# A change to a kernel

A Trainium2 kernel in Tile. Each change is traced through the code before it is run; then its result is given, and at the end why.

## The inputs

From the reference program:

~~~python
D_MODEL = 1024
BATCH = 1
SEQ = 1024
DEPTH = 1
EPS = 1e-6
POOL_WINDOWS = (2, 4, 8, 16)
N_POOL_GROUPS = len(POOL_WINDOWS)
POOL_WIDTH = D_MODEL // 2
POOL_GC = POOL_WIDTH // N_POOL_GROUPS
HEAD_DIM = 64
N_Q_HEADS = (D_MODEL // 2) // HEAD_DIM
N_KV_HEADS = 2
GROUP = N_Q_HEADS // N_KV_HEADS
ATTN_WIDTH = N_Q_HEADS * HEAD_DIM
KV_WIDTH = N_KV_HEADS * HEAD_DIM
WINDOW = 128
BLOCK = 128
NEG_INF = -1e30
ROPE_THETA = 500000.0
ROT_DIM = HEAD_DIM // 4
N_BRANCHES = 2
GATE_WIDTH = N_BRANCHES * D_MODEL
IN_SPLITS = (POOL_WIDTH, POOL_WIDTH + ATTN_WIDTH, POOL_WIDTH + ATTN_WIDTH + KV_WIDTH,
             POOL_WIDTH + ATTN_WIDTH + 2 * KV_WIDTH)
IN_WIDTH = POOL_WIDTH + ATTN_WIDTH + 2 * KV_WIDTH + GATE_WIDTH
D_FF = 4 * D_MODEL
kernel_name = "hybrid_pool_swa_sink_gated_block"
_drawn_inputs = setup_inputs
def setup_inputs(seed: int = 0) -> dict:
    key = jax.random.key(seed)
    ks = jax.random.split(key, 16)
    nrm = jax.random.normal
    f32 = jnp.float32
    def gain(k):
        return 1.0 + 0.1 * nrm(k, (DEPTH, D_MODEL), f32)
    return {
        "x": nrm(ks[0], (BATCH, SEQ, D_MODEL), f32),
        "g_mix_pre": gain(ks[1]),
        "w_in": nrm(ks[2], (DEPTH, D_MODEL, IN_WIDTH), f32) * D_MODEL ** -0.5,
        "b_in": 0.02 * nrm(ks[3], (DEPTH, IN_WIDTH), f32),
        "w_pool": nrm(ks[4], (DEPTH, N_POOL_GROUPS, POOL_GC, POOL_GC), f32) * POOL_GC ** -0.5,
        "pool_scale": 1.0 + 0.1 * nrm(ks[5], (DEPTH, POOL_WIDTH), f32),
        "attn_sinks": 0.5 * nrm(ks[6], (DEPTH, N_Q_HEADS), f32),
        "w_branch_pool": nrm(ks[7], (DEPTH, POOL_WIDTH, D_MODEL), f32) * POOL_WIDTH ** -0.5,
        "w_branch_attn": nrm(ks[8], (DEPTH, ATTN_WIDTH, D_MODEL), f32) * ATTN_WIDTH ** -0.5,
        "w_out": nrm(ks[9], (DEPTH, D_MODEL, D_MODEL), f32) * D_MODEL ** -0.5,
        "g_mix_post": gain(ks[10]),
        "g_mlp_pre": gain(ks[11]),
        "w_up": nrm(ks[12], (DEPTH, D_MODEL, D_FF), f32) * D_MODEL ** -0.5,
        "w_down": nrm(ks[13], (DEPTH, D_FF, D_MODEL), f32) * D_FF ** -0.5,
        "g_mlp_post": gain(ks[14]),
    }
def setup_inputs(seed=0):
    import zlib
    import numpy as np
    out = dict(_drawn_inputs(seed))
    spreads = {}
    factors = {'b_in': 3.3, 'attn_sinks': 8.0}
    for name, (base, spread) in spreads.items():
        noise = np.random.default_rng([zlib.crc32(name.encode()), seed]).standard_normal(out[name].shape)
        drawn = base * np.exp(spread * noise) if base else spread * noise
        out[name] = __import__('jax').numpy.asarray(drawn.astype(out[name].dtype))
    for name, factor in factors.items():
        out[name] = (out[name] * factor).astype(out[name].dtype)
    return out
~~~

## The kernel

This version passes the check below. Parts that the changes do not touch are left out, as marked.

~~~python
import numpy as np
from contextlib import ExitStack, nullcontext
import concourse.bass as bass
import concourse.tile as tile
from concourse import mybir
from concourse._compat import with_exitstack
F32 = mybir.dt.float32
F32R = mybir.dt.float32r
AF = mybir.ActivationFunctionType
ALU = mybir.AluOpType
AX = mybir.AxisListType
P = 128
S = 1024
D = 1024
NT = S // P
# ... lines 16 to 19 left out
NH = 8
# ... lines 21 to 27 left out
C_ID = 0
C_MASK = C_ID + P
C_CNT = C_MASK + 2 * P
C_N = C_CNT + 16
V_G = 0
V_BU = V_G + 8
V_BG = V_BU + 4
# ... lines 35 to 41 stand in the diff
    nc = tc.nc
    act, dve, pool, pe = nc.scalar, nc.vector, nc.gpsimd, nc.tensor
    cp = ctx.enter_context(tc.tile_pool(name="cp", bufs=1))
    bcp = ctx.enter_context(tc.tile_pool(name="bcp", bufs=2))
    st = ctx.enter_context(tc.tile_pool(name="st", bufs=3))
    wp = ctx.enter_context(tc.tile_pool(name="wp", bufs=6))
    sp = ctx.enter_context(tc.tile_pool(name="sp", bufs=3))
    psa_pool = tc.tile_pool(name="psa", bufs=1, space=bass.MemoryType.PSUM)
    psum = {"pool": psa_pool.__enter__(), "bufs": {"sc": 2, "mm": 4}}
    z_dram, y_dram, u_dram, s_dram = (spill[i:j] for i, j in ((0, 16), (16, 20), (20, 24), (24, 28)))
    cnt = [0]
    def nm(s):
        cnt[0] += 1
        return f"{s}_{cnt[0]}"
    def stage(shape):
        return st.tile([P] + shape, F32, tag="st", name=nm("st"))
# ... lines 58 to 61 left out
    ga_ = ctx.enter_context(tc.tile_pool(name="ga", bufs=6))
    ap_pool = tc.tile_pool(name="ap", bufs=1)
    ap_ = ap_pool.__enter__()
    def at(tag, bufs, shape, dt=F32):
        return ap_.tile([P] + shape, dt, tag=tag, name=nm(tag), bufs=bufs)
    def bank(tag, shape=None):
        return psum["pool"].tile([P] + (shape or [512]), F32, tag=tag, name=nm(tag), bufs=psum["bufs"][tag])
    def small(n=8, tag="sm"):
        return sp.tile([P, n], F32, tag=tag, name=nm(tag))
# ... lines 71 to 74 left out
    def split(hi, lo, src, eng=dve, first=None):
        if first is None:
            act.copy(hi, src)
# ... lines 78 to 80 left out
    def rsqrt(out_r, sums, n):
        s = small()
        act.activation(s[:, :n], sums, AF.Sqrt, scale=1.0 / D, bias=eps)
        ms = small()
        dve.tensor_scalar(ms[:, :n], sums, 1.0 / D, EPS, ALU.mult, ALU.add)
        r = small()
        dve.reciprocal(r[:, :n], s[:, :n])
        t = small()
        if n == 1:
            dve.scalar_tensor_tensor(t[:, :1], r[:, :1], r[:, :1], ms[:, :1], ALU.mult, ALU.mult)
        else:
            dve.tensor_tensor(t[:, :n], r[:, :n], r[:, :n], ALU.mult)
            dve.tensor_tensor(t[:, :n], t[:, :n], ms[:, :n], ALU.mult)
        dve.tensor_scalar(t[:, :n], t[:, :n], -0.5, 1.5, ALU.mult, ALU.add)
        dve.tensor_tensor(out_r, r[:, :n], t[:, :n], ALU.mult)
    ROOT_D = D ** -0.5
    def rsqrt_sum(out_r, a, b, n=1):
        s = small()
        ms = small()
        if n == 1:
            act.activation(s[:, :1], a, AF.Sqrt, bias=b)
            dve.tensor_tensor(ms[:, :1], a, b, ALU.add)
        else:
            dve.tensor_tensor(ms[:, :n], a, b, ALU.add)
            act.activation(s[:, :n], ms[:, :n], AF.Sqrt)
        r = small()
        dve.reciprocal(r[:, :n], s[:, :n])
        t = small()
        if n == 1:
            dve.scalar_tensor_tensor(t[:, :1], r[:, :1], r[:, :1], ms[:, :1], ALU.mult, ALU.mult)
        else:
            dve.tensor_tensor(t[:, :n], r[:, :n], r[:, :n], ALU.mult)
            dve.tensor_tensor(t[:, :n], t[:, :n], ms[:, :n], ALU.mult)
        dve.tensor_scalar(t[:, :n], t[:, :n], -0.5, 1.5, ALU.mult, ALU.add)
        dve.tensor_tensor(out_r, r[:, :n], t[:, :n], ALU.mult)
    cst = cp.tile([P, C_N], F32, name="cst")
    vec = cp.tile([P, V_N], F32, name="vec")
    snk = cp.tile([P, NH], F32, name="snk")
    nsnk = cp.tile([P, NH], F32, name="nsnk")
    r1 = cp.tile([P, NT], F32, name="r1")
# ... lines 121 to 127 left out
    warm = small(1, "warm")
    act.activation(warm, eps, AF.Identity)
    ident = cst[:, C_ID:C_ID + P]
    from_prev = cst[:, C_MASK:C_MASK + P].bitcast(mybir.dt.uint32)
    own_t = cst[:, C_MASK + P:C_MASK + 2 * P]
    neg = pad[:, :1]
    def bcast(src, n):
        t = bcp.tile([P, 1024], F32, tag="bc", name=nm("bc"))
        nc.sync.dma_start(t[:, :n], src.unsqueeze(0).broadcast_to([P, n]))
# ... lines 137 to 143 left out
    def mm_in(f, th, k, a=0, b=512):
        for j, (wh, xh) in enumerate(PASSES):
            pe.matmul(b_in[f, th][:, a:b], w_in_of(f, k, wh), xs_[k][th][:, xh, a:b],
                      start=k == 0 and j == 0 and a == 0, stop=k == NK - 1 and j == 2)
    b_in = {}
    for f in (0, 2):
        t = bank("sc", [2, 512])
        b_in[f, 0], b_in[f + 1, 0] = t[:, 0, :], t[:, 1, :]
    bz = bank("mm")
    for f in (4, 5):
        b_in[f, 0] = bank("mm")
    for j in range(9):
        pe.matmul(bz, zeros[:, :P], zeros, start=j == 0, stop=j == 8)
    def scaled(k, th, xs, a=0, b=512):
        t, gk = xs_[k][th], vec[:, V_G + k:V_G + k + 1]
        act.activation(t[:, 0, a:b], xs[:, a:b], AF.Identity, scale=gk)
        dve.scalar_tensor_tensor(t[:, 1, a:b], xs[:, a:b], gk, f32(t[:, 0, a:b]), ALU.mult, ALU.subtract)
    ssq = sp.tile([P, NT], F32, name="ssq", bufs=1)
    def square_row(n, t):
        nc.sync.dma_start(t, x[n])
# ... lines 164 to 176 stand in the diff
        nc.sync.dma_start(tables[th][:NR], rot[th])
    with tc.manual_schedule(engines={mybir.EngineType.PE}):
        for k in range(NK):
            if k % 2 == 0:
                xs = at("s4", 4, [S])
                wkv.append(ga_.tile([P, 2, 2, 256], F32R, tag="ga", name=nm("wkv")))
            xk = xs[:, k % 2 * 512:(k % 2 + 1) * 512]
            ws = stage([768]) if k else ws_first
            if k == 0:
                nc.sync.dma_start(vec, vecs)
# ... lines 187 to 192 left out
            xs_.append([xp.tile([P, 2, 512], F32R, tag="x", name=nm("x")) for _ in range(2)])
            q = wslot([2, 512]) if k < 6 else ga_.tile([P, 2, 512], F32R, tag="ga", name=nm("wq"))
            kv = wkv[-1]
            wq.append(q)
# ... lines 197 to 204 left out
            if k == 0:
                for a in (0, 256):
                    for f in range(4):
                        mm_in(f, 0, k, a, a + 256)
            elif k < 6:
                for f in range(4):
                    mm_in(f, 0, k)
# ... lines 212 to 223 stand in the diff
                xs = flat(yy.tile([P, 2, 512], F32, tag="y", name=nm("xs")))
# ... lines 225 to 232 stand in the diff
        a, b = pre[h] = stage([2, 2, 256]), stage([2, 2, 256])
        for t, c in ((a, 0), (b, 2)):
            for i in range(2):
                nc.sync.dma_start(t[:, i].rearrange("p m (k n) -> p m k n", n=P),
                                  w_ba[4 * h + i:4 * h + i + 3:2, :, c:c + 2, :].rearrange("m p k n -> p m k n"))
    def presum(h):
        (a11, a21), (a12, a22) = ([flat(t[:, i]) for i in range(2)] for t in pre[h])
        if h in summed:
            dve.tensor_tensor(a11, a22, a11, ALU.subtract)
            dve.tensor_tensor(a12, a12, a11, ALU.subtract)
            presum_store(h)
        else:
            dve.tensor_tensor(a22, a21, a22, ALU.add)
            dve.tensor_tensor(a21, a11, a21, ALU.subtract)
            summed.add(h)
# ... lines 248 to 251 left out
            nc.sync.dma_start(s_dram[2 * h:2 * h + 2, :, 256 * j:256 * j + 256].rearrange("m p c -> p m c"), t)
    presum_load(0)
    khi = at("khi", 1, [S], F32R)
    klo = at("klo", 1, [S], F32R)
# ... lines 256 to 275 stand in the diff
        turned[th] = [at("s4", 4, [2, 512])[:NR] for _ in range(2)]
        for i, o in enumerate(turned[th]):
            eng.tensor_tensor(o, t, tab[:NR, i, :].unsqueeze(1).broadcast_to([NR, 2, 512]), ALU.mult)
# ... lines 279 to 283 left out
    def rows_in(q, th, dst, m):
        for i, a, b, to in MOVES:
            q.dma_start(dst[to:to + b - a], raw_r[th][16 * m + a:16 * m + b, i, :])
    def keys_rest(q, th):
        t = raw_k[th] = at("s4", 4, [2, 512])[:, 0, :]
# ... lines 289 to 295 stand in the diff
    def split_v(src, tag, bufs):
        t = at(tag, bufs, [6, HD], F32R)
        pool.memset(f32(t[:, ::5, :]), 0.0)
        split(t[:, 1::3, :], t[:, 2:4, :], src, pool, pool)
        return flat(t)
    def split_q(n):
        qt = qts[n] = at("qt", 2, [2, 512], F32R)
        for i, src in enumerate(raw_q[n // 4]):
            hi, lo = (qt[:, h, i * 256:(i + 1) * 256].rearrange("p (m k) -> p m k", k=P) for h in range(2))
            split(hi, lo, src[:, :, n % 4 * P:(n % 4 + 1) * P])
    def post_v(n):
        b = bank("mm")
        t = tv[:, n * P:(n + 1) * P]
        pe.transpose(b[:, :P], t, ident)
        act.copy(t, b[:, :P])
        vf, old = (tv[:, i * P:(i + 1) * P].rearrange("p (h d) -> p h d", d=HD) for i in (n, max(n - 1, 0)))
        vs[n] = split_v(vf, "v", 4)
        if n:
            dv = at("df", 1, [2, HD])
            pool.tensor_tensor(dv, vf, old, ALU.subtract)
            dvs[n] = split_v(dv, "dv", 3)
    scores = {}
    SCALE = HD ** -0.5
    def wide(ap):
        return ap.unsqueeze(1).unsqueeze(1).broadcast_to([P, 2, 2, P])
# ... lines 321 to 323 left out
    def score(n, g):
# ... lines 325 to 327 left out
        if g == 0:
            scores[n] = at("s8", 3, [2, 4, P])
        s4 = scores[n][:, :, 2 * g:2 * g + 2, :]
        sb = bank("sc", [2, 2, 256])
        for i in range(2):
            m = 2 * g + i
            for j, (qx, kx) in enumerate(((0, klo), (1, khi), (0, khi))):
                for kv in range(2):
                    r = slice(kv * HD, (kv + 1) * HD)
                    pe.matmul(sb[:, kv, i, :nk], qt[r, qx, m * P:(m + 1) * P], kx[r, k0:k0 + nk],
                              start=j == 0, stop=j == 2)
        act.copy(s4, sb[:, :, :, nk - P:nk])
        prev[n, g] = s4, sb[:, :, :, :P] if n else wide(neg)
    prev, soft = {}, {}
    def score_prev(n, g):
        s4, other = prev.pop((n, g))
        dve.copy_predicated(s4, wide(from_prev), other)
    def softmax_max(n):
        s8 = scores[n].rearrange("p a b k -> p (a b) k")
        nmx, es, den = (sp.tile([P, NH], F32, tag=t, name=nm(t)) for t in ("nmx", "es", "den"))
        dve.tensor_reduce(nmx, s8, AX.X, ALU.max)
        dve.scalar_tensor_tensor(nmx, nmx, -SCALE, nsnk, ALU.mult, ALU.min)
        dve.tensor_tensor(es, snk, nmx, ALU.add)
        soft[n] = s8, nmx, es, den
    def softmax_exp(n, heads):
        s8, nmx, es, den = soft[n]
        if heads[0] == 0:
            act.activation(es, es, AF.Exp)
        for h in heads:
            act.activation(s8[:, h], s8[:, h], AF.Exp, scale=SCALE, bias=nmx[:, h:h + 1], accum_out=den[:, h:h + 1])
    def softmax_scale(n):
        s8, nmx, es, den = soft.pop(n)
        dve.tensor_tensor(den, den, es, ALU.add)
        dve.reciprocal(den, den)
        dve.tensor_tensor(s8, s8, den.unsqueeze(2).broadcast_to([P, NH, P]), ALU.mult)
    probs = {}
    def attend_t(n):
        s8 = scores.pop(n)
        pt = [at("s4", 4, [NH, P], F32R) for _ in range(2)]
        bs = bank("sc", [2, 4, P])
        for kv in range(2):
            for m in range(4):
                pe.transpose(bs[:, kv, m], s8[:, kv, m], ident)
        split(*(flat(t) for t in pt), bs.rearrange("p a b k -> p (a b k)"))
        probs[n] = pt, None
    def attend_own(n):
        if n:
            pt = probs[n][0]
            pc = [at("s4", 4, [NH, P], F32R) for _ in range(2)]
            for t, s in zip(pc, pt):
                dve.tensor_tensor(t, f32(s), own_t.unsqueeze(1).broadcast_to([P, NH, P]), ALU.mult)
            probs[n] = pt, pc
    WINDOW = ((HD, 0), (3 * HD, 4 * HD))
    def attend_v(n):
# ... lines 382 to 390 left out
        act.copy(flat(yt), flat(yb))
# ... lines 392 to 418 left out
    class Pairs:
# ... lines 420 to 472 left out
        def mm(self, b, p, i, kts=range(4), after=False):
# ... lines 474 to 479 left out
        def m1(self, p, b, f=None, chain=None):
# ... lines 481 to 483 left out
            if chain is None:
                act.copy(self.f0[p][:, 512:], b)
            else:
                self.start(p, chain, b)
        def start(self, p, b, src=None):
            act.copy(b, self.f0[p][:, 512:] if src is None else src)
            self.chain[p] = b
        def m6(self, p):
            b = self.chain[p]
            self.mm(b, p, 6, after=True)
            act.copy(self.f0[p][:, 512:], b)
# ... lines 495 to 497 left out
        def m7(self, p, f1):
            b = self.chain[p]
            self.mm(b, p, 7, after=True)
            self.copied = act.copy(f1[:, 512:], b)
# ... lines 502 to 551 left out
    def half(p, i):
        if i == 1:
            gt.f0[p] = ga_.tile([P, S], F32, tag="ga", name=nm("f0"))
        f, b = gt.f0[p], bank("mm")
        for kt in range(4):
            gt.mm(b, p, i, (kt,))
            if kt == 1:
                for th in range(2):
                    if hurry[0]:
                        due[th].append(lambda th=th: flush(between[th]))
# ... lines 562 to 564 left out
        act.copy(f[:, 512:] if i == 1 else f[:, :512], b)
        if i == 2:
            nc.sync.dma_start(f_spill(p), gt.f0.pop(p))
    def load_wb(gi):
        ws = stage([D])
        nc.sync.dma_start(ws, w_bp[gi])
        sc = vec[:, V_PS + gi:V_PS + gi + 1]
        def high():
            wb[gi] = wslot([D]), wslot([D])
            act.activation(wb[gi][0], ws, AF.Identity, scale=sc)
# ... lines 575 to 577 left out
    def wb_mm(gi):
        whi, wlo = wb[gi]
        t = ga_.tile([P, D], F32, tag="ga", name=nm("wt"))
        bs = [bank("mm") for _ in range(2)]
        for dj, b in enumerate(bs):
            if dj:
                yield 3 * 0.227
            for j, (ph, w) in enumerate(((0, whi), (1, whi), (0, wlo))):
                pe.matmul(b, wpts[0][:, ph, gi, :], w[:, dj * 512:(dj + 1) * 512], start=j == 0, stop=j == 2)
        for dj, b in enumerate(bs):
            act.copy(t[:, dj * 512:(dj + 1) * 512], b)
# ... lines 589 to 592 left out
    def f_spill(p):
        return u_dram[2 * p - 16] if p > 7 else z_dram[2 * p]
    def others():
        for f in (4, 5, 0, 1, 2, 3):
            b_in[f, 1] = bank("mm")
            for k in range(NK):
                mm_in(f, 1, k)
# ... lines 600 to 602 left out
                if k == NK - 1:
                    close_in(f, 1)
                    if f == 5:
                        keys_rest(nc.sync, 1)
                        turn(1, pool)
                        turn_end(1, pool)
# ... lines 609 to 615 stand in the diff
            if f == 2:
                gt.load(2 * spilled[0])
                between[0].append(lambda: gt.operand(spilled[0], 1))
# ... lines 619 to 624 stand in the diff
            between[0].append(lambda j=j: gt.operand(*steps[j + 3]))
            if i == 1:
                gt.load(2 * steps[j + 4][0])
            gi = 3 - j // 4
# ... lines 629 to 636 left out
    def fill(t):
        owed[0] += t
        while owed[0] > 0:
            c = next(stream, None)
            if c is None:
                owed[0] = 0.0
                return
            owed[0] -= c
    chains = {}
    def chain_start(gi):
        f = chains[gi][0]
        act.activation(f, f, AF.Identity, bias=vec[:, V_BU + gi:V_BU + gi + 1])
        chains[gi] = f, 1
    def chain_steps(gis):
        for gi in gis:
            f, step = chains[gi]
            w = WINDOWS[gi]
            if gi % 2 == 0:
                t = g32([S])
            elif 2 * step < w:
                t = ga_.tile([P, S], F32, tag="ga", name=nm("t"))
            elif gi == 1:
                t = tv
            else:
                t = gate_result()
            dve.tensor_tensor(t[:, step:], f[:, step:], f[:, :S - step], ALU.add)
            dve.tensor_copy(t[:, :step], f[:, :step])
            if step == 1:
                chain_u.append((gi, f))
            chains[gi] = t, 2 * step
    chain_u = []
    def chain_neg():
        if chain_u:
            gi, f = chain_u.pop(0)
            act.activation(f, f, AF.Identity, scale=-1.0 * WINDOWS[gi])
            nc.scalar.dma_start(u_dram[gi], f)
    pool_raw = {}
    def pool_diff(gi):
        w, (t, step) = WINDOWS[gi], chains.pop(gi)
        dve.scalar_tensor_tensor(t[:, :w - 1], t[:, :w - 1], 1.0 * w, cst[:, C_CNT:C_CNT + w - 1], ALU.mult, ALU.mult)
        nc.gpsimd.dma_start(t, u_dram[gi], accum_op=ALU.add)
        pool_raw[gi] = t
    def pool_split(gi, tile_):
        hi, lo = ysp[gi] = [flat(tile_([2, 512])) for _ in range(2)]
        t, r = pool_raw.pop(gi), 1.0 / WINDOWS[gi]
        act.activation(hi, t, AF.Identity, scale=r)
        dve.scalar_tensor_tensor(lo, t, r, f32(hi), ALU.mult, ALU.subtract)
    def gate_first(f, b):
        act.copy(f, b)
    def gate_close(m, f):
        gate_finish(m, f)
    def gate_finish(m, f):
        dve.tensor_tensor(f, f, rb, ALU.mult)
# ... lines 690 to 693 left out
    def gate_sigmoid(m, f):
        act.activation(f, f, AF.Sigmoid, bias=vec[:, V_BG + m:V_BG + m + 1])
        if m not in (14, 15):
            nc.scalar.dma_start(z_dram[m], f)
    def gate_close_third(m, f, b):
        act.copy(f[:, :512], b)
# ... lines 700 to 705 left out
    def load_x(kt, place):
        for k in (kt, 4 + kt):
            t = place()
            nc.sync.dma_start(t, xt[k])
            raw_x.setdefault(kt, []).append(t)
    def scale_gate(kt):
        a = raw_x[kt][0]
        act.activation(a, a, AF.Identity, scale=vec[:, V_G + kt:V_G + kt + 1])
    def sum_gate(kt):
        gb = vec[:, V_G + 4 + kt:V_G + 5 + kt]
# ... lines 716 to 724 left out
            for i, n in enumerate(names):
                gt.X[n][kt] = hi[:, i, :], lo[:, i, :]
    for kt in range(4):
        for n, (k, th) in (("B11", (kt, 0)), ("B21", (4 + kt, 0)), ("B22", (4 + kt, 1))):
# ... lines 729 to 767 stand in the diff
        softmax_exp(0, range(3))
        fill(2.5)
        score_all(1)
        softmax_exp(0, range(3, 8))
        score_prev(1, 0)
        score_prev(1, 1)
        fill(0.7)
        softmax_scale(0)
        post_v(1)
# ... lines 777 to 779 left out
        wpts.append(wpt)
        fill(3.7)
        for n in range(NT):
            attend_t(n)
            attend_own(n)
            if n == 0:
                presum(1)
            flush(due[0])
            if n + 1 < NT:
                early = 1.0 if n > 2 else 0.0
                softmax_exp(n + 1, range(4))
                fill(early)
                softmax_exp(n + 1, range(4, 8))
# ... lines 793 to 804 stand in the diff
            if n == 6:
                scale_gate(0)
                sum_gate(0)
# ... lines 808 to 812 left out
            hurry[0] = n < NT - 3
            fill(1.2 if n < NT - 1 else 0.0)
            hurry[0] = False
            if n + 2 < NT:
                score_all(n + 2)
                if n == 0:
                    presum(1)
# ... lines 820 to 823 left out
            flush(due[1])
            fill({5: 2.0, 6: 2.6, 7: 0.0}.get(n, 0.6))
            if n + 2 < NT:
# ... lines 827 to 833 stand in the diff
            if n + 2 < NT:
                softmax_max(n + 2)
            if n:
# ... lines 837 to 839 left out
        fill(1e3)
# ... lines 841 to 845 left out
        attend_sum(NT - 1)
# ... lines 847 to 857 left out
    def g_place():
        return g32([S])
    def load_f0(p):
        f = gt.f0[p] = ga_.tile([P, S], F32, tag="ga", name=nm("f0")) if 1 <= p <= 7 else g32([S])
# ... lines 862 to 866 left out
    def load_pair_of(p):
        gt.load(2 * p)
        gt.load(2 * p + 1, xp.tile([P, NK, P], F32, tag="x", name=nm("r1")) if p < 6 and p % 2 == 0 else g32([NK, P]))
    with tc.manual_schedule(engines={mybir.EngineType.PE, mybir.EngineType.DVE, mybir.EngineType.Activation,
# ... lines 871 to 873 left out
        gt.m1(6, bank("mm"), ga_.tile([P, S], F32, tag="ga", name=nm("f0")))
        gt.split37(8, wslot)
        gt.split56(8, wslot)
        gt.m1(7, bank("mm"), ga_.tile([P, S], F32, tag="ga", name=nm("f0")))
# ... lines 878 to 888 left out
        held = g32([2, 512])
        b3 = {p: bank("at") for p in (8, 9)}
        gt.mm(b3[8], 8, 3)
        act.copy(held[:, 0, :], b3[8])
        gt.operand(9, 4)
        gt.mm(b3[9], 9, 3)
        act.copy(held[:, 1, :], b3[9])
# ... lines 896 to 898 left out
        act.activation(warm, r1[:, :1], AF.Sigmoid)
# ... lines 900 to 938 left out
    def attn_hi(name, o, tile_):
        attn[name] = hi, _ = tile_([2, 512]), tile_([2, 512])
        act.copy(flat(hi), flat(attn_raw[o]))
# ... lines 942 to 949 left out
    def attn_diff(o, other):
        t = attn_raw[o]
        act.activation(flat(t), flat(t), AF.Identity, scale=-1.0)
# ... lines 953 to 964 left out
    V, U = slice(512, 1024), slice(0, 512)
    with tc.manual_schedule(engines=MANUAL):
# ... lines 967 to 971 left out
        gt.mm(gt.chain[0], 0, 6, after=True)
        act.copy(gt.f0[0][:, V], gt.chain[0])
# ... lines 974 to 978 left out
        gt.mm(gt.chain[0], 0, 7, after=True)
        gt.split37(1, wslot)
        for p in range(1, 7):
# ... lines 982 to 991 left out
            act.copy(f1[:, V], b)
# ... lines 993 to 998 left out
            act.copy(gt.f0[p][:, V], c)
# ... lines 1000 to 1005 left out
            act.copy(f1[:, U], b)
            dve.tensor_tensor(f1, f1, rb, ALU.mult)
# ... lines 1008 to 1014 left out
            dve.tensor_tensor(f0, f0, rb, ALU.mult)
# ... lines 1016 to 1028 left out
    def gate_load(m):
        t = g32([S])
        nc.sync.dma_start(t, z_dram[m])
# ... lines 1032 to 1052 left out
    def ba_sums_hi(p):
        hi = wslot([NK, P])
        act.copy(flat(hi), flat(ba_sums[p]))
# ... lines 1056 to 1061 left out
    def ba_mm(b, p, i, after=False):
# ... lines 1063 to 1067 left out
    def ba_m1(p):
        ba_first[p], ba_chain[p] = bank("at"), bank("mm")
        ba_mm(ba_first[p], p, 1)
        act.copy(ba_chain[p], ba_first[p])
    def ba_m2(p):
        b, z = ba_first.pop(p), ba_z[p][0]
        ba_mm(b, p, 2, after=True)
        dve.tensor_tensor(z[:, U], z[:, U], b, ALU.mult)
    def ba_m6(p):
        ba_f[p] = ga_.tile([P, S], F32, tag="ga", name=nm("fv"))
        ba_mm(ba_chain[p], p, 6, after=True)
        act.copy(ba_f[p][:, U], ba_chain[p])
# ... lines 1080 to 1082 left out
    def ba_m7(p):
        f, z = ba_f[p][:, V], ba_z[p][1]
        ba_mm(ba_chain[p], p, 7, after=True)
        act.copy(f, ba_chain[p])
# ... lines 1087 to 1090 left out
        ba_mm(b, p, 4, after=True)
# ... lines 1092 to 1094 left out
        ba_mm(b, p, 3, after=True)
        dve.tensor_tensor(f, f, b, ALU.add)
        dve.tensor_tensor(z[:, V], z[:, V], f, ALU.mult)
    with tc.manual_schedule(engines=MANUAL):
        c, e, f0 = gt.chain.pop(6), gt.fifth.pop(6), gt.f0.pop(6)
        f1, g0, g1 = gate_result(), gt.f0.pop(7), g32([S])
# ... lines 1101 to 1106 left out
        act.copy(f1[:, V], c)
        dve.tensor_tensor(f1[:, V], f1[:, V], e, ALU.add)
        gt.operand(7, 4)
        gt.mm(c, 6, 4, after=True)
# ... lines 1111 to 1113 left out
        gt.mm(e, 6, 3, after=True)
# ... lines 1115 to 1129 left out
        gt.mm(b7, 7, 4, after=True)
# ... lines 1131 to 1137 left out
        gt.mm(b5, 7, 3, after=True)
# ... lines 1139 to 1190 left out
        act.activation(dst, src, AF.Identity, scale=-1.0)
# ... lines 1192 to 1195 left out
    def merged(m):
        zp = zm[m]
        first, second = zp[:, :512], zp[:, 512:]
        if m < 4:
            if m % 2 == 0:
                s3raw.append(ga_.tile([P, 2, 512], F32, tag="ga", name=nm("s3")))
# ... lines 1202 to 1243 left out
        for th in range(2):
# ... lines 1245 to 1287 left out
    junk_b = bcp.tile([P, D], F32, tag="bc", name="junk_b")
# ... lines 1289 to 1302 left out
    def wo_mm(bs, a, w, after=False):
# ... lines 1304 to 1313 left out
    def out_sq(n, h):
        act.activation(junk_b[:, :512], ct[n][:, h * 512:(h + 1) * 512], AF.Square, scale=ROOT_D,
                       accum_out=osq[:, h, n:n + 1])
    def root(ns):
        ms = ort[:, 1, ns]
        dve.scalar_tensor_tensor(ms, osq[:, 0, ns], EPS, osq[:, 1, ns], ALU.add, ALU.add)
        act.activation(ort[:, 0, ns], ms, AF.Sqrt)
    def invert(ns):
        s, ms, r, t = (ort[:, i, ns] for i in range(4))
# ... lines 1323 to 1363 left out
        act.activation(t3, b12, AF.Identity, scale=g1)
# ... lines 1365 to 1384 left out
    def up_close0(m, f):
        act.activation(f[:, 512:], f[:, 512:], AF.Relu)
        act.activation(f, f, AF.Square)
        def store():
# ... lines 1389 to 1392 left out
            s4 = (g32([S]) if m < 2 * NF0 else bcp.tile([P, S], F32, tag="bc", name=nm("s4")))
# ... lines 1394 to 1570 left out
    B_OF = {"B11": (0, 0), "B12": (0, 1), "B21": (1, 0), "B22": (1, 1)}
# ... lines 1572 to 1577 left out
    def w_block(name, s_):
        h, dj = B_OF[name]
        return w_rows[s_, h][:, :, dj * 512:(dj + 1) * 512]
    def m1_late(p):
        up.m1(p, bank("mm"), bcp.tile([P, S], F32, tag="bc", name=nm("f0")) if p < 6 else None)
# ... lines 1583 to 1645 left out
    up.rest(0, ga_.tile([P, S], F32, tag="ga", name="f1_first"), b6, b7, bank("at"), done=(6, 7),
            b4=bank("mm"))
    for p in range(1, NP):
# ... lines 1649 to 1682 left out
        if last:
            up.rest(p, g32([S]), b6, bank("mm"), bank("at"), done=(6,))
# ... lines 1685 to 1689 left out
        up.m7(p, g32([S]))
# ... lines 1691 to 1694 left out
    gfin_b = bcast(g_mlp_post, D)
# ... lines 1696 to 1702 left out
    def acc4(name):
        return [dl.tile([P, 512], F32, tag="acc", name=nm(name), bufs=4) for _ in range(4)]
# ... lines 1705 to 1708 left out
    sq = sp.tile([P, 2, NT], F32, tag="fsq", name="fsq", bufs=1)
    rr = sp.tile([P, NT], F32, tag="frr", name="frr", bufs=1)
    junk = dl.tile([P, 512], F32, tag="junk", name="junk", bufs=1)
    res, xf = {}, {}
    def held(name, dt=F32):
# ... lines 1714 to 1722 left out
    def operands(i, s_):
        r = (s_ + NS // 2) % NS if i == 7 else s_
        if i == 3 or i == 7 and s_ < NS // 2:
            if s_ == 0:
                fo = [h[:, k] for h in (dl.tile([P, 2, 2, 512], F32R, tag="c12", name=nm("c12f"), bufs=1),)
                      for k in range(2)] if i == 3 else [held("hold", F32R) for _ in range(2)]
# ... lines 1729 to 1749 left out
        if i == PRODUCTS[-1] and s_ >= NS - 2:
            fo, wo_ = ([held("hold", F32R) for _ in range(2)] for _ in range(2))
# ... lines 1752 to 1778 left out
    def quarters(i, s_, ft, wt):
# ... lines 1780 to 1782 left out
        f2, w2 = [wslot([3, 256]) for _ in range(2)], [ar([4, 256]) for _ in range(2)]
        split(*f2, fs)
        split(*w2, tt)
        f1, w1 = [wslot([4, 256]) for _ in range(2)], [ar([4, 256]) for _ in range(2)]
        split(*f1, halved(ft))
        for k in (slice(2, 4), slice(0, 1)):
# ... lines 1789 to 1796 left out
    def quarters_mm(i, s_):
# ... lines 1798 to 1800 left out
        if s_ == 0:
            order = (5, 6, 1, 7, 3, 2, 4) if i == 5 else (5, 6, 1, 3, 7, 2, 4)
            mine, other = ("mm", "at") if i == 5 else ("at", "mm")
            for q in order:
                part[q] = bank(other if q in ONTO else mine, [2, 256])
                if q in onto:
                    act.copy(part[q], block_of(u4, *ONTO[q]))
# ... lines 1808 to 1814 left out
    def quarters_close(i):
# ... lines 1816 to 1818 left out
        act.copy(a, part[1])
# ... lines 1820 to 1831 left out
    def down_mm(i, s_, bs, after, order, last=(NS - 1, 1)):
# ... lines 1833 to 1836 left out
                          start=not after and s2 == 0 and k2 == 0 and j == 0,
                          stop=(s2, k2) == last[:2] and j == 2, skip_group_check=after)
    def fin_sq(n, dj, v):
# ... lines 1840 to 1845 stand in the diff
    squared = []
    def read_x1(n, t):
        nc.sync.dma_start(flat(t), x1_dram[n])
        with tc.issue_after(squared[-1].ins):
            act.activation(flat(t), flat(t), AF.Identity, scale=ort[:, 4, n:n + 1])
# ... lines 1851 to 1853 left out
    def scaled_eps():
        q = ort[:, 5, :]
        dve.reciprocal(ort[:, 4, :], r1)
        dve.tensor_tensor(q, r1, r1, ALU.mult)
        dve.scalar_tensor_tensor(q, q, EPS, nsq, ALU.mult, ALU.add)
        dve.scalar_tensor_tensor(ort[:, 6, :], q, EPS, q, ALU.mult, ALU.mult)
    def add_eps(ns, dj):
        dve.tensor_tensor(sq[:, dj, ns], sq[:, dj, ns], ort[:, 6, ns], ALU.add)
    def fin_out(n, hv):
        if n not in xf:
            read_x1(n, stage([2, 512]))
        for dj in (1, 0):
            o = xf[n][:, dj, :]
            dve.scalar_tensor_tensor(o, hv[dj][n % 4], rr[:, n:n + 1], o, ALU.mult, ALU.add)
            (nc.scalar if dj and n == NT - 1 else nc.sync).dma_start(out[n][:, dj * 512:(dj + 1) * 512], o)
    def last_tile(i, n, b, order):
        t = n - 4
        sums = small(2, "sq")
        b2 = bank("at", [256])
        for h, o in ((0, b[:, :256]), (1, b2)):
            c = slice(h * 256, (h + 1) * 256)
            for s2, k2, _ in order:
# ... lines 1876 to 1882 left out
                dve.tensor_tensor(u[t][:, c], u[t][:, c], b2, ALU.add)
            act.activation(junk[:, c], u[t][:, c], AF.Square, scale=ROOT_D, accum_out=sums[:, h:h + 1])
        e = small()[:, :1]
# ... lines 1886 to 1892 stand in the diff
        dve.scalar_tensor_tensor(t2, t2, 3.0, r, ALU.subtract, ALU.mult)
        xo = flat(xf[n])
        for q, a, b_, h in ((nc.scalar, 512, 1024, v[t]), (nc.sync, 0, 256, c11[t][:, :256]),
                            (nc.scalar, 256, 512, c11[t][:, 256:])):
# ... lines 1897 to 1906 left out
    c11, c12 = acc4("c11"), []
    AHEAD = 2
    def after_sixth(t):
# ... lines 1910 to 1912 left out
        if t == 3:
            add_eps(slice(0, 4), 1)
            rsqrt_sum(rr[:, 0:4], sq[:, 0, 0:4], sq[:, 1, 0:4], 4)
    def after_seventh(t, b):
# ... lines 1917 to 1929 stand in the diff
    def loads(j):
        for name, first, n in LOADS:
            if 0 <= j - first < n:
                later(name, j - first)
    SUMS = {j: [] for j in range(NS * len(PRODUCTS))}
    for s_ in range(NS):
        SUMS[8 + s_].append((first_sum, s_))
    for s_ in range(NS):
        SUMS[min(9 + s_, 15)].append((quarter_sums, s_))
        SUMS[(17, 18, 20, 21, 23, 24, 25, 26)[s_]].append((second_sum, s_))
        SUMS[(25, 26, 34, 36, 22, 22, 23, 24)[s_]].append((third_sum, s_))
        SUMS[43 + s_].append((last_sum, s_))
    for s_ in range(NS):
        SUMS[27 + s_ // 2].append((quarter_sums, s_))
# ... lines 1944 to 1946 left out
    def ends(j):
        if 40 <= j < 44:
            fin_half(j - 40, 0, c11[j - 40])
# ... lines 1950 to 1953 left out
        if j in OUT_AT:
            fin_out(OUT_AT.index(j), (c11, c12))
# ... lines 1956 to 1967 left out
    def down_step(j, i, s_):
# ... lines 1969 to 2004 left out
        for t in range(4):
            if i == 1:
                act.copy(u[t], bs[t])
            elif i == 2:
                act.copy(c11[t], bs[t])
            elif i == 4:
# ... lines 2011 to 2014 left out
                    with tc.manual_schedule(engines=CORE):
                        last_tile(i, n, bs[t], late[-2:])
                    continue
# ... lines 2018 to 2025 stand in the diff
            operands(*steps[j])
        for j, step in enumerate(steps[:-1]):
            down_step(j, *step)
    down_step(len(steps) - 1, *steps[-1])
    rpool.__exit__(None, None, None)
def _layout(inputs):
# ... lines 2032 to 2034 left out
    w_in, b_in = a["w_in"][0], a["b_in"][0]
    def tiles(w):
# ... lines 2037 to 2039 left out
        for g, (i, j) in enumerate(((slice(0, h), slice(h, ROT)), (slice(h, ROT), slice(0, h)))):
            ts.append(np.concatenate([p for m in range(4) for p in (q[:, m, i], q[:, 4 + m, j])]
# ... lines 2042 to 2047 left out
    consts = np.zeros((P, C_N), f)
    consts[:, C_ID:C_ID + P] = np.eye(P, dtype=f)
    consts[:, C_MASK:C_MASK + P] = np.triu(np.ones((P, P), f), 1)
    consts[:, C_MASK + P:C_MASK + 2 * P] = np.triu(np.ones((P, P), f))
    inv = f(THETA) ** (-np.arange(0, ROT, 2, dtype=f) / f(ROT))
    ang = np.arange(S, dtype=f)[:, None] * inv[None, :].astype(f)
# ... lines 2054 to 2056 left out
    consts[:, C_CNT:C_CNT + 16] = (f(1.0) / np.arange(1, 17, dtype=f))[None, :]
    vecs = np.concatenate([
        a["g_mix_pre"][0].reshape(8, P).T,
        b_in[:512].reshape(4, P).T,
        b_in[1280:].reshape(16, P).T,
# ... lines 2062 to 2067 stand in the diff
        ("x", x.reshape(NT, P, D)),
        ("consts", consts),
        ("vecs", c(vecs)),
        ("sinks", c(a["attn_sinks"][0])),
# ... lines 2072 to 2085 left out
def kernel(**inputs):
# ... lines 2087 to 2090 left out
    for name, arr in _layout(inputs):
        arrays[f"in_{name}_dram"] = np.ascontiguousarray(arr)
        args.append(nc.dram_tensor(f"in_{name}_dram", arr.shape, F32, kind="ExternalInput").ap())
    x1 = nc.dram_tensor("x1_dram", (NT, P, D), F32, kind="Internal").ap()
    spill = nc.dram_tensor("spill_dram", (28, P, S), F32, kind="Internal").ap()
    wbp = nc.dram_tensor("wbp_dram", (8, P, 4, P), F32, kind="Internal").ap()
    fd = nc.dram_tensor("f_dram", (NF // 2, P, 9, 512), F32, kind="Internal").ap()
    out = nc.dram_tensor("out_0_dram", (NT, P, D), F32, kind="ExternalOutput").ap()
# ... lines 2099 to 2101 left out
    return r.results[0]["out_0_dram"].reshape(1, S, D)
~~~

## The check

Each version is built for the chip and then run in the instruction-level simulator with its race detector on. The run must end, and the outputs must be finite and agree with the reference within bounds. A version can fail by a data race, a semaphore race, a deadlock, NaN or inf, wrong values, a read of memory that it has not written, or a refusal by the build. The simulator fills memory that was never written with NaN and refuses most reads of bytes that still belong to an earlier tile. Tile gives a tile its slot at its first write; tiles of one tag take their slots in the order in which the code first writes them, while other ready work may be reordered; a deadlock over slots is found when the kernel is built.

## Change 1, to the kernel above

~~~diff
--- before.py
+++ after.py
@@ -35,7 +35,8 @@
 V_PS = V_BG + 16
 V_ONE = V_PS + 4
 V_BQ = V_ONE + 1
-V_N = V_BQ + 6
+V_BV = V_BQ + 6
+V_N = V_BV + 1
 @with_exitstack
 def block_kernel(ctx: ExitStack, tc, xt, x, consts, vecs, sinks, rot, g_post, g_mlp, g_mlp_post,
                  w_qkv, w_u, w_g, w_pool, w_bp, w_ba, w_o, w_up, w_dn, x1_dram, spill, wbp_dram, f_dram, out):
@@ -164,13 +165,18 @@
         act.activation(t, t, AF.Square, accum_out=ssq[:, n:n + 1])
     rb = bcp.tile([P, 1024], F32, tag="bc", name="rb_all")
     tv = bcp.tile([P, 1024], F32, tag="bc", name="tv")
+    def factors(th):
+        n = slice(4 * th, 4 * th + 4)
+        rsqrt(r1[:, n], ssq[:, n], 4)
+        t = rows_of[th] = at("s4", 4, [2, 512])[:, 0, :]
+        dve.tensor_copy(t.rearrange("p (n k) -> p n k", k=P), r1[:, n].unsqueeze(2).broadcast_to([P, 4, P]))
     def make_rb(th):
-        c, n = slice(th * 512, (th + 1) * 512), slice(4 * th, 4 * th + 4)
-        rsqrt(r1[:, n], ssq[:, n], 4)
-        row = z_dram[0][0][c]
-        nc.gpsimd.dma_start(row.rearrange("(n p) -> p n", p=P), r1[:, n])
-        nc.gpsimd.dma_start(rb[:, c], row.unsqueeze(0).broadcast_to([P, 512]))
+        b, t = bank("mm"), rows_of.pop(th)
+        for n in range(4):
+            pe.transpose(b[:, n * P:(n + 1) * P], t[:, n * P:(n + 1) * P], ident)
+        act.copy(rb[:, th * 512:(th + 1) * 512], b)
     NR = 80
+    squares_late, rows_of = {}, {}
     tables = {}
     def load_table(th):
         tables[th] = at("s4", 4, [2, 512])
@@ -212,12 +218,12 @@
             if k < 6:
                 for f in (4, 5):
                     mm_in(f, 0, k)
-        for f in (4, 5, 0, 1, 2, 3):
+        for f in (4, 5, 0, 1):
             for k in (6, 7):
                 mm_in(f, 0, k)
+        nc.sync.dma_start(cst, consts)
         for n in range(4):
             square_row(n, at("qkv", 3, [S]) if n < 3 else at("s4", 4, [S]))
-        make_rb(0)
         load_table(0)
         for k in range(NK):
             if k % 2 == 0:
@@ -225,8 +231,8 @@
             nc.sync.dma_start(xs[:, k % 2 * 512:(k % 2 + 1) * 512], xt[k][:, 512:])
             scaled(k, 1, xs[:, k % 2 * 512:(k % 2 + 1) * 512])
         for n in range(4, NT):
-            square_row(n, at("s8", 3, [2, 4, P]).rearrange("p a b k -> p (a b k)") if n < 7 else at("s4", 4, [S]))
-    nc.sync.dma_start(cst, consts)
+            squares_late[n] = at("s8", 3, [2, 4, P]).rearrange("p a b k -> p (a b k)") if n < 7 else at("s4", 4, [S])
+            nc.sync.dma_start(squares_late[n], x[n])
     nc.sync.dma_start(snk, sinks.unsqueeze(0).broadcast_to([P, NH]))
     pre = {}
     def presum_load(h):
@@ -256,20 +262,27 @@
     vs, dvs = {}, {}
     qts = {}
     raw_r, raw_q = {}, {}
+    unbiased = {}
+    def wide_s8():
+        return at("s8", 3, [2, 4, P]).rearrange("p a b k -> p a (b k)")
     def raw_in(f, th):
         if f == 4:
             raw_r[th] = at("qkv", 3, [2, 512])
         elif f == 0:
             raw_q[th] = [yy.tile([P, 2, 512], F32, tag="y", name=nm("q")) if th else at("qkv", 3, [2, 512])]
         elif f == 2:
-            raw_q[th].append(at("qkv", 3, [2, 512]))
+            raw_q[th].append(wide_s8() if th else at("qkv", 3, [2, 512]))
     def raw_of(f, th):
         return raw_r[th][:, f - 4, :] if f > 3 else raw_q[th][f // 2][:, f % 2, :]
     def close_in(f, th):
         raw_in(f, th)
-        t = raw_of(f, th)
+        t = o = raw_of(f, th)
+        if f < 4 and not th:
+            if f % 2 == 0:
+                unbiased[f // 2] = wide_s8()
+            t = unbiased[f // 2][:, f % 2]
         dve.tensor_tensor(t, b_in.pop((f, th)), rb[:, th * 512:(th + 1) * 512], ALU.mult)
-        act.activation(t, t, AF.Identity, bias=vec[:, V_BQ + f:V_BQ + f + 1])
+        act.activation(o, t, AF.Identity, bias=vec[:, V_BQ + f:V_BQ + f + 1])
     turned, raw_k = {}, {}
     def turn(th, eng):
         t, tab = raw_r[th][:NR], tables.pop(th)
@@ -289,7 +302,8 @@
         q.dma_start(t[:48], raw_r[th][NR:, 0, :])
         q.dma_start(t[NR:], raw_r[th][NR:, 1, :])
     def values_out(q, th, m):
-        q.dma_start(tv[32 * m:32 * m + 32, th * 512:(th + 1) * 512], raw_of(m, th)[48:80])
+        q.dma_start(tv[32 * m:32 * m + 32, th * 512:(th + 1) * 512],
+                    raw_of(m, th)[48:80] if th else unbiased[m // 2][48:80, m % 2])
     def split_k(th):
         c = slice(th * 512, (th + 1) * 512)
         split(khi[:, c], klo[:, c], raw_k.pop(th))
@@ -609,7 +623,8 @@
                         rows_in(nc.sync, 1, raw_k[1], 4)
                     elif f < 4:
                         values_out(nc.sync, 1, f)
-                        rows_in(nc.sync, 1, raw_of(f, 1), f)
+                    if f in (1, 2, 3):
+                        rows_in(nc.sync, 1, raw_of(f - 1, 1), f - 1)
                     if f == 1:
                         split_k(1)
                 yield 3 * 0.227
@@ -619,6 +634,8 @@
         gt.load(2 * spilled[1])
         steps = [(p, i) for p in spilled + (6, 7) for i in (1, 2)]
         for j, (p, i) in enumerate(steps[:16]):
+            if j == 1:
+                rows_in(nc.sync, 1, raw_of(3, 1), 3)
             if j == 0:
                 between[0].append(lambda: gt.operand(*steps[1]))
                 between[0].append(lambda: gt.operand(*steps[2]))
@@ -729,39 +746,45 @@
             gt.X[n][kt] = xs_[k][th]
     LOW, HIGH = range(4), range(4, 8)
     with tc.manual_schedule(engines={mybir.EngineType.PE, mybir.EngineType.DVE, mybir.EngineType.Activation}):
+        factors(0)
+        make_rb(0)
+        for f in (2, 3):
+            for k in (6, 7):
+                mm_in(f, 0, k)
+        for n in range(4, NT):
+            act.activation(squares_late[n], squares_late[n], AF.Square, accum_out=ssq[:, n:n + 1])
         close_in(4, 0)
         close_in(5, 0)
         turn(0, dve)
         keys_rest(nc.sync, 0)
-        load_table(1)
-        for m in (0, 1):
-            close_in(m, 0)
-            values_out(nc.scalar, 0, m)
-        make_rb(1)
-        dve.tensor_scalar(nsnk, snk, -1.0, None, ALU.mult)
         turn_end(0, dve)
         rows_in(nc.sync, 0, raw_k[0], 4)
-        for m in (2, 3):
+        for m in range(4):
             close_in(m, 0)
-            values_out(nc.scalar, 0, m)
-        for m in (0, 1):
-            rows_in(nc.sync, 0, raw_of(m, 0), m)
-        for m in (2, 3):
-            rows_in(nc.scalar, 0, raw_of(m, 0), m)
+            rows_in((nc.sync, nc.scalar, nc.scalar, nc.gpsimd)[m], 0, raw_of(m, 0), m)
+        for m in range(4):
+            values_out(nc.gpsimd, 0, m)
+        load_table(1)
+        factors(1)
+        fill(4.0)
+        make_rb(1)
         act.activation(warm, r1[:, :1], AF.Exp)
-        fill(5.4)
+        fill(1.4)
+        presum(0)
+        presum(0)
+        dve.tensor_scalar(nsnk, snk, -1.0, None, ALU.mult)
         split_k(0)
+        fill(6.5)
         split_q(0)
-        fill(3.4)
+        fill(1.6)
         score_all(0)
-        presum(0)
+        act.activation(tv[:, :512], tv[:, :512], AF.Identity, bias=vec[:, V_BV:V_BV + 1])
         score_prev(0, 0)
         score_prev(0, 1)
         softmax_max(0)
-        post_v(0)
         split_q(1)
         fill(2.2)
-        presum(0)
+        post_v(0)
         wps = stage([4, P])
         nc.sync.dma_start(wps, w_pool)
         presum_load(1)
@@ -793,12 +816,12 @@
                 softmax_scale(n + 1)
                 if n != 2:
                     flush(lazy)
-                if n + 2 < NT:
-                    split_q(n + 2)
                 fill((5.0 if n == 1 else 4.4) - early)
                 hurry[0] = True
                 fill(1.4)
                 hurry[0] = False
+                if n + 2 < NT:
+                    split_q(n + 2)
             else:
                 fill(4.0)
                 split_gate(0, lambda: xp.tile([P, 2, 512], F32R, tag="x", name=nm("T")))
@@ -827,7 +850,6 @@
                 post_v(n + 2)
             if n == 4:
                 load_x(0, lambda: at("qkv", 3, [S]))
-            if n == 5:
                 gt.load(16, at("qkv", 3, [NK, P]))
             if n == 6:
                 gt.load(17, yy.tile([P, NK, P], F32, tag="y", name="r17"))
@@ -1840,6 +1862,15 @@
         squared.append(act.activation(junk, v, AF.Square, scale=ROOT_D, accum_out=sq[:, dj, n:n + 1]))
     def fin_gain(dj, o, v):
         dve.tensor_tensor(o, v, gfin_b[:, dj * 512:(dj + 1) * 512], ALU.mult)
+    def half_gain(dj, o, v):
+        dve.scalar_tensor_tensor(o, v, -0.5, gfin_b[:, dj * 512:(dj + 1) * 512], ALU.mult, ALU.mult)
+    def rsqrt_late(out_r, a, b):
+        s, ms, r, t = (small()[:, :1] for _ in range(4))
+        act.activation(s, a, AF.Sqrt, bias=b)
+        dve.tensor_tensor(ms, a, b, ALU.add)
+        dve.reciprocal(r, s)
+        dve.scalar_tensor_tensor(t, r, r, ms, ALU.mult, ALU.mult)
+        dve.scalar_tensor_tensor(out_r, t, 3.0, r, ALU.subtract, ALU.mult)
     def fin_half(n, dj, v):
         fin_sq(n, dj, v)
         fin_gain(dj, v, v)
@@ -1886,7 +1917,7 @@
         dve.tensor_tensor(e, sq[:, 1, n:n + 1], sums[:, 0:1], ALU.add)
         s, ms, r, t2 = (small()[:, :1] for _ in range(4))
         act.activation(s, sums[:, 1:2], AF.Sqrt, bias=e)
-        dve.scalar_tensor_tensor(c11[t], u[t], -0.5, gfin_b[:, :512], ALU.mult, ALU.mult)
+        half_gain(0, c11[t], u[t])
         dve.tensor_tensor(ms, sums[:, 1:2], e, ALU.add)
         dve.reciprocal(r, s)
         dve.scalar_tensor_tensor(t2, r, r, ms, ALU.mult, ALU.mult)
@@ -1917,13 +1948,11 @@
         dve.tensor_tensor(v[t], v[t], b, ALU.add)
         dve.tensor_tensor(u[t], u[t], b, ALU.add)
         fin_sq(4 + t, 1, v[t])
+        half_gain(1, v[t], v[t])
         if t == 3:
-            dve.scalar_tensor_tensor(v[t], v[t], -0.5, gfin_b[:, 512:], ALU.mult, ALU.mult)
             add_eps(slice(4, NT), 1)
             for n in range(4, NT):
                 load_x1(n)
-        else:
-            fin_gain(1, v[t], v[t])
     TAGS = {1: ("at",) * 4, 3: ("at", "mm", "mm", "mm"), 7: ("mm", "at", "at", "at"), 4: ("at", "mm", "mm", "mm")}
     banks = {}
     LOADS = (("B11", 4, 3), ("B12", 5, 8), ("B22", 13, 8), ("B21", 41, 8))
@@ -2018,8 +2047,8 @@
                 down_mm(i, s_, bs, False, late)
                 dve.tensor_tensor(u[t], u[t], bs[t], ALU.add)
                 fin_sq(n, 0, u[t])
-                fin_gain(0, c11[t], u[t])
-                rsqrt_sum(rr[:, n:n + 1], sq[:, 0, n:n + 1], sq[:, 1, n:n + 1])
+                half_gain(0, c11[t], u[t])
+                rsqrt_late(rr[:, n:n + 1], sq[:, 0, n:n + 1], sq[:, 1, n:n + 1])
                 fin_out(n, (c11, v))
     with tc.manual_schedule(engines={mybir.EngineType.DVE}):
         for j in range(1, AHEAD):
@@ -2062,6 +2091,7 @@
         a["pool_scale"][0].reshape(4, P).T,
         np.ones((P, 1), f),
         tiles(b_in[None, 512:1280]).reshape(6, P).T,
+        b_in[1152:1280, None],
     ], axis=1)
     return [
         ("xt", c(x.T).reshape(NK, P, S)),
~~~

### Trace

1. The hunks in order.
 - `V_BV`: `vec` becomes 40 columns wide.
 - `factors`/`make_rb`: `rb` is built from a spread copy in tag s4, four transposes into an "mm" bank, and an ACT copy. The DRAM row is dropped.
 - First PE block: f 2 and 3 lose k 6 and 7, `cst` is loaded earlier, and the squares of n 4 to 7 are only loaded.
 - `wide_s8`, `unbiased`: new s8 users, one fewer qkv user.
 - `values_out` takes a different source for th 0.
 - `others`: `rows_in` lags by one f, and m=3 comes at `j == 1`.
 - The prologue is reordered, with a bias on `tv[:, :512]`.
 - `split_q(n + 2)` moves after two fills; `gt.load(16)` moves to n == 4.
 - Tail: `half_gain`, `rsqrt_late`.
 - `_layout`: one more column.

2. Vector columns. 8+4+16+4+1+6 = 39, so V_BV = 39 and V_N = 40. The concatenation adds `b_in[1152:1280, None]`, shape (128,1), last. IN_SPLITS is 512, 1024, 1152, 1280, so this is the value bias. Rows `32*m` of `tv` are value channels, and `post_v` reads them as "(h d)". The row order inside `tiles` is left out; natural order is what `post_v` needs. The size goes from 156 to 160 bytes.

3. `factors`. t[p, n*128+k] = r1[p, 4th+n]. The transpose gives b[k, n*128+p] = r1[p, 4th+n], the factor of token 128n+p on every partition, which is what the broadcast gave. Operands are fp32, as in `post_v`. Four transposes in one bank do not accumulate, and the Trainium skill (PSUM) calls such packing fine. `ident` comes from `cst`, now loaded before the squares. `rsqrt` with n=4 writes s, ms, r, t with three slots; s is last read by the reciprocal before t is written.

4. Are all ssq columns written first? `factors(0)` reads columns 0 to 3, from `square_row`. `factors(1)` reads 4 to 7, from the ACT loop above it. Both hold.

5. PE groups. f 2 and 3 lack k 6 and 7 in the first block. The second block issues them after `make_rb(0)`, and `close_in(2, 0)` comes later. The transposes use another bank: mm order is bz, f4, f5, rb0, four slots. None of the four f2/f3 chunks has k == 0, so none starts a group. The last pass of k 7 carries the stop.

6. Does `fill(4.0)` reach `close_in(4, 1)` before `make_rb(1)` writes `rb[:, 512:]`? One chunk costs 0.681. Five leave 0.595, the sixth leaves -0.086, so k 0 to 5 of f=4 run. Then `make_rb(1)` is traced. `fill(1.4)` leaves 0.633 after the seventh and runs the eighth, with the close, ending at -0.048. The close reads written bytes. Bank mm: f4 of th 1 takes bz's slot and rb1 takes one freed by `close_in(4, 0)` or the rb copy.

7. Tag s4, four slots. First writes: four xs, square 3, table 0, square 7, rows 0, two `turned`, raw_k 0, table 1, rows 1, raw_k 1, two `turned`.
 - At rows 0: table 0 and square 7 live; a slot is free.
 - At the second `turned`: square 7 was read by ACT and rows 0 by PE, so table 0 plus two remain.
 - At table 1 and rows 1: raw_k 0 lives, `turned` was consumed by `turn_end(0, dve)`, making three.
 - `split_k(0)` precedes `fill(6.5)`, which runs ten chunks (6.452: nine leave 0.323, ten -0.358), 18 in all. Chunk 16 does `keys_rest` and `turn(1, pool)`: table 1, raw_k 1 and two `turned` make exactly four; rows 1 went after its transposes.
 No cycle here.

8. Tag s8, three slots. Squares 4 to 6, then unbiased 0 and 1. The squares are read by ACT before `close_in(0, 0)`. scores[0] is the third; scores[1] reuses unbiased 0, released by `values_out` DMAs already issued. `raw_q[1][1]` comes at chunk 40 (27.2). The printed prologue fills total 22.6, so it falls around trip n=0. Live then: at most scores 0 and 1 plus it. `attend_t(n)` precedes `score_all(n + 2)` on every trip, so two score tiles plus this one fit until `split_q(7)` at n=5. At n=6 nothing new is scored. Its rearranged shape is [P,2,512], as `split_q` expects.

9. Tag qkv, three slots. After the squares: raw_r 0, two q tiles, raw_r 1. raw_r 1 is first written at chunk 8, after every `rows_in` of th 0 is traced. At n=4 three tiles are wanted: two from `load_x`, one from `gt.load(16)`. The q tiles ended with `split_q(3)` in trip n=1 and raw_r 1 with the last `rows_in`. All three are free.

10. Values of th 0. `rows_in` may overwrite rows 48:80 of `raw_of(m, 0)` before `values_out`. The source is now `unbiased[m // 2][48:80, m % 2]`, which receives only the DVE product; ACT writes the biased result to `o`. The bias reaches `tv[:, :512]` by the ACT line, traced after all four copies and before `post_v(0)`. th 1 is copied with bias into columns 512 and up, so no double bias. m 0 to 3 fill all 128 partitions.

11. Values and rows of th 1. At f, `values_out(f)` precedes `rows_in(f - 1)`, and f-1's values were copied one f earlier. Row 3 moves at `j == 1`, after f=3 (chunk 48, 32.7) and step j=0. Could `split_q(4)` be traced first? It is now in trip n=2 after its fills: 22.6 + 7.6 (n=0) + 8.2 (n=1) + 5.8 = 44.2. Step j=0 has four kt groups, about 2.7 if each costs what a chunk does, so row 3 is at about 35.4. The yields of `half` are left out, but the margin is near 9.

12. `split_q(n + 2)` still precedes `score_all(n + 2)`, in the same trip. Tag qt has two slots and the tile of n was consumed earlier. `split_q(0)` follows all `rows_in` of th 0. Both `presum(0)` calls follow `presum_load(0)`, and `presum_load(1)` still follows them.

13. Queues and tag bc. The gpsimd DMAs of th 0 are issued before `turn(1, pool)`, and none waits on it. `rb` is first written by `make_rb(0)`, `tv` after it, two slots.

14. Tail. With t = r·r·ms, `rsqrt_late` gives (t-3)r. Times -0.5·v·g this is r(1.5-0.5t)·v·g, the old Newton result. Both halves must carry -0.5 for n 4 to 7: `half_gain(1, v[t], v[t])` is for every t, `half_gain(0, ...)` for u in both paths. `last_tile` already used the (t2-3)·r form. Rows 0 to 3 keep `fin_gain` and `rsqrt_sum`. The square reads v before the in-place gain. Four small tiles on three slots: s is released by the reciprocal before t. `[P,1]` scalars and SBUF operands are legal.

15. Weighing. No printed line gives a fault. The riskiest new access is `close_in(4, 1)` reading `rb[:, 512:]`, closed by `fill(4.0)` stopping at the sixth chunk. Next is the late row move of m=3, which rests on partly unseen yields with a wide margin. The forecast is a pass.

Verdict before the run: it passes the check (chance of passing: 86 in 100).

### Result

The version passed the check.

## Why change 1 passed

A near version deadlocked:

~~~text
DeadlockException: Deadlock detected!
Tile v_196_1270 (needed by I-1271, InstMemset from kernel.py::310) is waiting for a slot of tag 'v' of pool 'ap' (bufs=4); all of that tag's slots are held by v_102_691, v_111_762, v_132_935, v_163_1105.
Tile dv_198_1276 (needed by I-1277, InstMemset from kernel.py::310) is waiting for a slot of tag 'dv' of pool 'ap' (bufs=3); all of that tag's slots are held by dv_113_768, dv_134_941, dv_165_1111.
Tile bc_611_3797 (needed by I-3798, InstDMACopy from kernel.py::137) is waiting for a slot of tag 'bc' of pool 'bcp' (bufs=2); all of that tag's slots are held by rb_all_113, tv_114.
[cut]
~~~

From that version to this one:

~~~diff
--- before.py
+++ after.py
@@ -264,4 +264,6 @@
     raw_r, raw_q = {}, {}
     unbiased = {}
+    def wide_s8():
+        return at("s8", 3, [2, 4, P]).rearrange("p a b k -> p a (b k)")
     def raw_in(f, th):
         if f == 4:
@@ -270,5 +272,5 @@
             raw_q[th] = [yy.tile([P, 2, 512], F32, tag="y", name=nm("q")) if th else at("qkv", 3, [2, 512])]
         elif f == 2:
-            raw_q[th].append(at("qkv", 3, [2, 512]))
+            raw_q[th].append(wide_s8() if th else at("qkv", 3, [2, 512]))
     def raw_of(f, th):
         return raw_r[th][:, f - 4, :] if f > 3 else raw_q[th][f // 2][:, f % 2, :]
@@ -278,5 +280,5 @@
         if f < 4 and not th:
             if f % 2 == 0:
-                unbiased[f // 2] = at("s8", 3, [2, 4, P]).rearrange("p a b k -> p a (b k)")
+                unbiased[f // 2] = wide_s8()
             t = unbiased[f // 2][:, f % 2]
         dve.tensor_tensor(t, b_in.pop((f, th)), rb[:, th * 512:(th + 1) * 512], ALU.mult)
@@ -849,5 +851,4 @@
             if n == 4:
                 load_x(0, lambda: at("qkv", 3, [S]))
-            if n == 5:
                 gt.load(16, at("qkv", 3, [NK, P]))
             if n == 6:
~~~

The easiest place to break is the second query tile of the second half, `raw_q[1][1]`. `close_in(2, 1)` first writes it at chunk 40, once 39 × 0.681 = 26.56 has been spent. The prologue fills total 22.6, so this falls in `fill((5.0 if n == 1 else 4.4) - early)` of trip n=0.

In the near version it took tag `qkv` (three slots). These were held by raw_r 1, which `rows_in` reads until `j == 1`, and by both first-half query tiles. `split_q(3)` still reads those tiles, and this change puts it after the fills of trip n=1. DVE is in manual order, so the close waits for a slot that only later work frees. The rule is from the code: a slot needed at a first write must not depend on instructions queued behind that write.

`wide_s8() if th else at("qkv", 3, [2, 512])` moves the tile to `s8`. There `attend_t(0)` has already read scores[0] and scores[1] is live. The next score tile, in `score_all(2)`, still finds a third slot.

The message fits a stall in trip n=0. Four `v` tiles and three `dv` tiles are held, as `post_v` of n=0 to 3 would leave them, and the fifth `v` waits. The named `v`, `dv` and `bc` waits are then likely downstream. The printed part names no `qkv` wait.

On a chip. No chip run of this version is shown, and a pass in the simulator leaves that open.

The trace in hindsight. The forecast was right. Steps 8 and 9 decided it: chunk 40 placed in trip n=0, one `s8` slot left for the tile, and three `qkv` slots free at n=4. Neither step said why the tile had to leave `qkv`, and step 15 ranked `rb[:, 512:]` as riskiest instead. Step 11 guessed the cost of `half`, whose yields are left out, and step 2 took the row order in `tiles` as natural; the pass settles both for the simulator. The slot doubts of steps 7 to 9 are settled too.

To carry over. When a reader of a tile is moved behind interleaved work in a manually ordered kernel, count that tag's live tiles at each first write inside that work, and check that no slot needed at such a write is freed only by the moved reader.
